# A change to a kernel

A Trainium2 kernel in Tile. Each change is traced through the code before it is run; then its result is given, and at the end why.

## The inputs

From the reference program:

~~~python
D_MODEL = 2048
BATCH = 1
SEQ = 256
DEPTH = 2
CHUNK = 64
PE_DIM = 256
EPS = 1e-6
RNN_WIDTH = 2048
RNN_BLOCKS = 16
RNN_BLOCK = 128
CONV_WIDTH = 4
LRU_C = 8.0
ATT_HEADS = 16
HEAD_DIM = 128
KV_HEADS = 4
ATT_WIDTH = 2048
KV_WIDTH = 512
IDX_HEADS = 16
IDX_DIM = 64
TOPK_MAX = 256
Q_BLOCK = 128
N_BUCKETS = 32
MAX_DISTANCE = 128
SG_CHUNK = 128
SG_GROUPS = 16
SG_GROUP = 128
SG_WIDTH = 2048
EVEN_SPLITS = (RNN_WIDTH, RNN_WIDTH, ATT_WIDTH, KV_WIDTH, KV_WIDTH, ATT_WIDTH, IDX_HEADS * IDX_DIM, IDX_DIM, IDX_HEADS)
EVEN_IN = 2 * RNN_WIDTH + 2 * ATT_WIDTH + 2 * KV_WIDTH + IDX_HEADS * IDX_DIM + IDX_DIM + IDX_HEADS
ODD_IN = 3 * SG_WIDTH
N_EVEN = (DEPTH + 1) // 2
N_ODD = DEPTH // 2
kernel_name = 'hybrid_rglru_dsa_sgu_trunk'
_first_inputs = setup_inputs
~~~

The reference program's inputs, by name, type and shape:

~~~text
x: float32 [1, 256, 2048]
p: float32 [2, 1, 256, 256]
norm_gain: float32 [2, 2048]
rel_bias: float32 [32, 16]
even_w_in: float32 [1, 2048, 10320]
conv_w: float32 [1, 4, 2048]
conv_b: float32 [1, 2048]
lru_w_r: float32 [1, 16, 128, 128]
lru_b_r: float32 [1, 16, 128]
lru_w_i: float32 [1, 16, 128, 128]
lru_b_i: float32 [1, 16, 128]
lru_lambda: float32 [1, 2048]
q_norm: float32 [1, 128]
k_norm: float32 [1, 128]
even_w_out: float32 [1, 4096, 2048]
odd_w_in: float32 [1, 2048, 6144]
sg_ln_g: float32 [1, 2048]
sg_ln_b: float32 [1, 2048]
sg_w_s: float32 [1, 16, 128, 128]
sg_b_s: float32 [1, 16, 128]
odd_w_out: float32 [1, 2048, 2048]
pe_w: float32 [2, 256, 2048]
pe_gate_norm: float32 [2, 2048]
pe_w_gate: float32 [2, 2048, 2048]
~~~

## The kernel

This version passes the check below. Parts that the changes do not touch are left out, as marked.

~~~python
from collections import deque
from contextlib import ExitStack
import concourse.bass as bass
import concourse.tile as tile
from concourse import mybir
from concourse._compat import with_exitstack
import concourse._compat as _compat
def _quiet(msg, *args, **kwargs):
    pass
_compat.warn_once_per_call_stack = _quiet
_compat.log.warn_once_per_call_stack = _quiet
bass.log.warn_once_per_call_stack = _quiet
F32 = mybir.dt.float32
F32R = mybir.dt.float32r
AF = mybir.ActivationFunctionType
OP = mybir.AluOpType
AX = mybir.AxisListType
PSUM = bass.MemoryType.PSUM
DRAM = bass.MemoryType.DRAM
T = 256
D = 2048
KT = 16
PAIRS = 8
H = 16
KV = 4
IH = 16
EPS = 1e-6
IDX_SCALE = (64 ** -0.5) * (16 ** -0.5)
NEG = -1e30
OUT_OF_RANGE = -3.0e38
TAKEN = -3.4e38
TAKEN_ABOVE = -3.39e38
GELU_C = 0.7978845608028654
GELU_A = 0.044715
C_NG = 0
C_PG = 32
C_CW = 64
C_CB = 128
C_BR = 144
C_BI = 160
C_LAM = 176
C_QN = 192
C_KN = 193
C_ALL = 194
N_BUCKET_COLS = 384
LOADS_AHEAD = 5
class Kept(list):
    pass
class Chunk:
    def __init__(self, ap, cols, mm, half=False):
        self.ap, self.cols, self.mm, self.half = ap, cols, mm, half
        self.prev = self.next = self.raw = self.hl = None
        self.spawn = []
    def follows(self, prev):
        self.prev = prev
        if prev is not None:
            prev.next = self
class Trunk:
    def __init__(self, ctx, tc, a):
        self.tc, self.nc, self.a = tc, tc.nc, a
        pool = lambda name, bufs, **k: ctx.enter_context(tc.tile_pool(name=name, bufs=bufs, **k))
        self.const = pool("const", 1)
        self.small = pool("small", 4)
        self.wraw = pool("wraw", 14)
        self.whl = pool("whl", 4)
        self.buf = pool("buf", 56)
        self.ps = pool("ps", 8, space=PSUM)
        self.dram = pool("dram", 1, space=DRAM)
        self.chunks = []
        self.bg = []
        self.n = 0
        self.done = set()
    def name(self, s):
        self.n += 1
        return f"{s}{self.n}"
    def t(self, shape=(128, 512), dt=F32, name="t"):
        return self.buf.tile(list(shape), dt, tag="b", name=self.name(name))
    def sm(self, shape, name="s"):
        return self.small.tile(shape, F32, tag="s" + "x".join(map(str, shape)), name=self.name(name))
    def kept(self, shape, name="c"):
        return self.const.tile(list(shape), F32, name=self.name(name))
    def pa(self, name="pa"):
        return self.ps.tile([128, 512], F32, tag="a", name=self.name(name))
    def pg(self, name="pg"):
        return self.ps.tile([128, 512], F32, tag="a", name=self.name(name))
    def spawn(self, gen, delay=0):
        self.bg.append([delay, gen])
    def advance(self):
        for e in list(self.bg):
            if e[0] > 0:
                e[0] -= 1
                continue
            try:
                step = next(e[1])
                e[0] = (step or 1) - 1
            except StopIteration:
                self.bg.remove(e)
    def until(self, *keys):
        while not all(k in self.done for k in keys):
            yield
    def wl(self):
        i = self.wnext
        self.wnext += 1
        return [self.a["w"][i, :, o:o + 1024] for o in (0, 1024)]
    def issue_load(self, j):
        c = self.chunks[j]
        if c.prev is None:
            c.raw = self.wraw.tile([128, 1024], F32, tag="raw", name=self.name("raw"))
            self.nc.sync.dma_start(c.raw[:, :c.cols], c.ap)
    def issue_split(self, j):
        nc = self.nc
        c = self.chunks[j]
        raw = c.raw[:, :c.cols]
        hi = self.whl.tile([128, 1024], F32R, tag="hi", name=self.name("hi"))
        lo = self.whl.tile([128, 1024], F32R, tag="lo", name=self.name("lo"))
        nc.scalar.activation(hi[:, :c.cols], raw, AF.Copy)
        self.last_lo = nc.vector.tensor_tensor(lo[:, :c.cols], raw, hi[:, :c.cols].bitcast(F32), op=OP.subtract)
        c.hl = (hi, lo)
        if c.next is not None:
            c.next.raw = c.raw
            nc.gpsimd.dma_start(c.raw, c.next.ap, accum_op=OP.add)
    def feed(self, j, ahead=2):
        while self.next_split < len(self.chunks) and self.next_split <= j + ahead:
            while self.next_load < len(self.chunks) and self.next_load <= self.next_split + LOADS_AHEAD:
                self.issue_load(self.next_load)
                self.next_load += 1
            self.issue_split(self.next_split)
            self.next_split += 1
    def unit(self, aps, acts, post, n=512, nk=KT, bank=None):
        st = {}
        bank = bank or self.pg
        def mm(c):
            def f(hi, lo):
                if c == 0:
                    st["ps"] = [bank(), bank()]
                xs = acts()
                for t in range(2):
                    ts = slice(t * 128, (t + 1) * 128)
                    ps = st["ps"][t][:, :n]
                    for k in range(2):
                        kt = c * 2 + k
                        xh, xl = xs[kt // 2]
                        wh, wl = hi[:, k * n:(k + 1) * n], lo[:, k * n:(k + 1) * n]
                        xh, xl = xh[:, kt % 2, ts], xl[:, kt % 2, ts]
                        self.nc.tensor.matmul(ps, xh, wh, start=(kt == 0), stop=False)
                        self.nc.tensor.matmul(ps, xh, wl, start=False, stop=False)
                        self.last_mm = self.nc.tensor.matmul(ps, xl, wh, start=False, stop=(kt == nk - 1))
                if c == nk // 2 - 1:
                    post(st["ps"])
            return f
        return [Chunk(aps[c], 2 * n, mm(c)) for c in range(nk // 2)]
    def wunit(self, acts, post):
        return self.unit(sum((self.wl() for _ in range(4)), []), acts, post)
    def put(self, *lists):
        for x in lists:
            self.chunks += x
    def spair(self, p, acts, sums, post):
        nc = self.nc
        blk = lambda b, c: self.a["w7"][p, b, c]
        st = {}
        x = lambda par, t: lambda j, i: acts()[j][i][:, par, t * 128:(t + 1) * 128]
        z = lambda n: lambda j, i: sums()[j][i][:, n]
        def first(b):
            if st.get(b) is None:
                st[b] = self.pg(b)
                return True
            return False
        def mm(b, a, c):
            def f(hi, lo):
                new = first(b)
                for k in range(2):
                    j = 2 * c + k
                    wh, wl = hi[:, k * 512:(k + 1) * 512], lo[:, k * 512:(k + 1) * 512]
                    ah, al = a(j, 0), a(j, 1)
                    nc.tensor.matmul(st[b], ah, wh, start=new and k == 0, stop=False, skip_group_check=True)
                    nc.tensor.matmul(st[b], al, wh, start=False, stop=False, skip_group_check=True)
                    self.last_mm = nc.tensor.matmul(st[b], ah, wl, start=False, stop=(c == 3 and k == 1),
                                                    skip_group_check=True)
                if c == 3:
                    after[b].pop(0)()
            return f
        def z_p1():
            st["p1"] = self.t(name="p1")
            nc.scalar.activation(st["p1"], st["Z"], AF.Copy)
        def z_p2():
            st["c11"] = self.t(name="c11")
            nc.scalar.activation(st["c11"], st["Z"], AF.Copy)
        def v_p5():
            st["c22"] = self.t(name="c22")
            nc.vector.tensor_tensor(st["c22"], st["V"], st["p1"], op=OP.add)
        def u_p6():
            c = st["c12"] = self.t(name="c12")
            nc.vector.tensor_tensor(c, st["U"], st["p1"], op=OP.add)
            nc.vector.scalar_tensor_tensor(c, st["V"], -1.0, c, op0=OP.mult, op1=OP.subtract)
        def u_p7():
            nc.vector.scalar_tensor_tensor(st["c22"], st["U"], -1.0, st["c22"], op0=OP.mult, op1=OP.subtract)
            post[1](Kept([st["c12"], st["c22"]]))
        def u_p4():
            nc.vector.tensor_tensor(st["p1"], st["U"], st["p1"], op=OP.add)
            post[0](Kept([st["c11"], st["p1"]]))
        after = {"Z": [z_p1, z_p2], "V": [v_p5, lambda: None], "U": [u_p6, u_p7, u_p4]}
        out, chains = [], {}
        for b, w, chain, a in (("Z", 0, 0, x(0, 0)), ("Z", 2, 1, x(1, 0)), ("V", 1, 0, z(1)), ("V", 3, 2, z(3)),
                               ("U", 3, 0, z(2)), ("U", 1, 2, z(0)), ("U", 2, 0, x(1, 1))):
            for c in range(4):
                q = Chunk(blk(w, c), 1024, mm(b, a, c), half=c % 2 == 0)
                q.follows(chains.get((chain, c)))
                chains[chain, c] = q
                out.append(q)
        return out
    def zip(self, cs, ss):
        cs, out = list(cs), []
        for i, q in enumerate(ss):
            out.append(q)
            if i % 2 and cs:
                out.append(cs.pop(0))
        self.chunks += out + cs
    def sums(self, pt, g):
        nc = self.nc
        xe = self.t([128, T], name="xe")
        nc.scalar.activation(xe, pt[:, 0], AF.Copy, scale=g[:, 0:1])
        a11, a21 = xe[:, 0:128], xe[:, 128:256]
        a12, a22 = pt[:, 1, 0:128], pt[:, 1, 128:256]
        s = self.t([128, 4, 128], name="s")
        nc.vector.scalar_tensor_tensor(s[:, 1], a22, g[:, 1:2], a21, op0=OP.mult, op1=OP.subtract)
        nc.vector.tensor_tensor(s[:, 0], a11, a21, op=OP.subtract)
        nc.vector.scalar_tensor_tensor(s[:, 3], a12, g[:, 1:2], a11, op0=OP.mult, op1=OP.subtract)
        nc.vector.scalar_tensor_tensor(s[:, 2], s[:, 1], -1.0, a11, op0=OP.mult, op1=OP.subtract)
        nc.vector.tensor_tensor(s[:, 3], s[:, 1], s[:, 3], op=OP.subtract)
        return s
    def split(self, src, gain=None, scale=None):
        nc = self.nc
        hi = self.t(src.shape, F32R, "xh")
        lo = self.t(src.shape, F32R, "xl")
        if gain is not None:
            for s in range(2):
                g = gain[:, s:s + 1]
                nc.scalar.activation(hi[:, s], src[:, s], AF.Copy, scale=g)
                nc.vector.scalar_tensor_tensor(lo[:, s], src[:, s], g, hi[:, s].bitcast(F32),
                                               op0=OP.mult, op1=OP.subtract)
        elif scale is not None:
            nc.scalar.activation(hi, src, AF.Copy, scale=scale)
            nc.vector.scalar_tensor_tensor(lo, src, scale, hi.bitcast(F32), op0=OP.mult, op1=OP.subtract)
        else:
            nc.scalar.activation(hi, src, AF.Copy)
            nc.vector.tensor_tensor(lo, src, hi.bitcast(F32), op=OP.subtract)
        return hi, lo
    def fm(self, a0, a1, name="fm"):
        pt = self.pa(name)
        with self.tc.issue_after(self.last_mm.ins):
            for k in range(2):
                for t, x in ((0, a0), (1, a1)):
                    self.nc.tensor.transpose(pt[:, k * T + t * 128:k * T + (t + 1) * 128],
                                             x[:, k * 128:(k + 1) * 128], self.ident)
        return pt.rearrange("p (a b) -> p a b", a=2)
    def rms(self, ss, key):
        nc = self.nc
        m = self.sm([128, 2])
        nc.vector.tensor_reduce(m, ss, axis=AX.X, op=OP.add)
        nc.vector.tensor_scalar(m, m, 1.0 / D, EPS, op0=OP.mult, op1=OP.add)
        r = self.kept([128, 4], "r" + key)
        nc.gpsimd.tensor_tensor(r[:, 0:2], m, self.mhalf[:, 0:2], op=OP.pow)
        nc.gpsimd.tensor_scalar(r[:, 2:4], r[:, 0:2], 0.5, None, op0=OP.mult)
        self.r[key] = r
        self.done.add("r" + key)
    def rt(self, key, t):
        return self.r[key][:, t:t + 1]
    def rth(self, key, t):
        return self.r[key][:, 2 + t:3 + t]
    def consts(self):
        nc, a = self.nc, self.a
        self.cols = self.kept([128, C_ALL], "cols")
        nc.sync.dma_start(self.cols, a["cols"])
        self.ident = self.kept([128, 128], "ident")
        nc.gpsimd.dma_start(self.ident, a["ident"])
        self.mhalf = self.kept([128, 8], "mhalf")
        nc.gpsimd.memset(self.mhalf, -0.5)
        warm = self.kept([128, 8], "warm")
        nc.scalar.activation(warm, self.mhalf, AF.Tanh)
        self.r = {}
    def bias_table(self):
        nc, a = self.nc, self.a
        rel = self.kept([32, H], "rel")
        nc.gpsimd.dma_start(rel, a["rel_bias"])
        oh = self.kept([32, N_BUCKET_COLS], "oh")
        nc.gpsimd.dma_start(oh, a["onehot"])
        yield 4
        ps = self.pa("bt")
        with self.tc.issue_after(self.last_mm.ins):
            nc.tensor.matmul(ps[:H, :N_BUCKET_COLS], rel, oh, start=True, stop=True)
        sb = self.t([H, N_BUCKET_COLS], name="bt")
        nc.scalar.activation(sb, ps[:H, :N_BUCKET_COLS], AF.Copy)
        bd = self.bias_d = self.dram.tile([H, 128, 512], F32, name="bias_d")
        yield
        nc.scalar.dma_start(bass.AP(tensor=bd.tensor, offset=bd.offset, ap=[[128 * 512, H], [513, 128], [1, 383]]),
                            sb[:, None, :383].to_broadcast([H, 128, 383]))
        self.done.add("bias")
    def lru_params(self):
        nc = self.nc
        lam = self.cols[:, C_LAM:C_LAM + 16]
        sm = lambda: self.kept([128, 16], "lp")
        ab, e, w, w2, acc, den = sm(), sm(), sm(), sm(), sm(), sm()
        self.sp2, self.spm4 = sm(), sm()
        self.hbr, self.hbi = sm(), sm()
        nc.vector.scalar_tensor_tensor(ab, lam, -1.0, lam, op0=OP.mult, op1=OP.max)
        nc.vector.tensor_scalar(self.hbr, self.cols[:, C_BR:C_BR + 16], 0.5, None, op0=OP.mult)
        nc.vector.tensor_scalar(self.hbi, self.cols[:, C_BI:C_BI + 16], 0.5, None, op0=OP.mult)
        nc.scalar.activation(e, ab, AF.Exp, scale=-1.0)
        nc.vector.tensor_scalar(den, e, 2.0, None, op0=OP.add)
        nc.vector.reciprocal(den, den)
        nc.vector.tensor_tensor(w, e, den, op=OP.mult)
# ... lines 312 to 409 left out
    def evac(self, ps, key, name):
        out = []
        for t in range(2):
            x = ps[t] if isinstance(ps, Kept) else self.t(name=name)
            self.nc.scalar.activation(x, ps[t], AF.Copy, scale=self.rt(key, t))
            out.append(x)
        return out
    def head_sums(self, xs, ss):
        sq = self.t([128, 128], name="sq")
        for t in range(2):
            for h in range(4):
                x = xs[t][:, h * 128:(h + 1) * 128]
                self.nc.vector.scalar_tensor_tensor(sq, x, 1.0, x, op0=OP.mult, op1=OP.mult, accum_out=ss[:, t, h:h + 1])
    def flat(self, x):
        return x.rearrange("p a b -> p (a b)")
# ... lines 425 to 429 left out
        ss = self.sm([128, 2, 4])
# ... lines 431 to 450 left out
    def v_task(self, ps):
        self.v = self.evac(ps, "x", "v")
        self.done.add("v")
        yield
# ... lines 455 to 458 left out
        ss = self.sm([128, 2, 4])
# ... lines 460 to 480 left out
        nc.gpsimd.dma_start(bt, bass.AP(tensor=bd.tensor, offset=bd.offset + h0 * 128 * 512 + 127,
                                        ap=[[512, 128], [128 * 512, 2], [1, T]]))
# ... lines 483 to 495 left out
        parts = ((0, 256, 1), (256, 384, 0))
# ... lines 497 to 544 left out
    def gb_task(self, g, ps):
        nc = self.nc
        out = []
        for t in range(2):
            th = self.t(name="gb")
            nc.scalar.activation(th, ps[t], AF.Tanh, scale=self.rth("x", t))
            nc.vector.scalar_tensor_tensor(th, th, 1.0, ps[t], op0=OP.add, op1=OP.mult)
            out.append(th)
        self.sgb[g] = out
        self.done.add(f"gb{g}")
        yield
# ... lines 556 to 570 left out
    def xa_task(self, c, ps):
# ... lines 572 to 574 left out
        st = [None, None]
# ... lines 576 to 585 left out
        for p, (a0, d, ti) in enumerate(st):
            j = 2 * c + p
            h = self.t([128, 2, T], name="hs")
            for s in range(2):
                nc.vector.tensor_tensor_scan(h[:, s], a0[:, s], d[:, s], 0.0, op0=OP.mult, op1=OP.add)
# ... lines 591 to 594 left out
    def lru_gates(self, j, xa, st, p):
        nc = self.nc
        col = lambda c: self.cols[:, c:c + 1]
        w = self.t([128, 4, 128], name="lw")
        nc.gpsimd.dma_start(w, self.a["lru_w"][j])
        xc = self.t([128, 2, T], name="xc")
        for s in range(2):
            f = 2 * j + s
            nc.scalar.activation(xc[:, s], xa[:, s], AF.Identity, bias=col(C_CB + f), scale=col(C_CW + 48 + f))
        for s in range(2):
            f = 2 * j + s
            for k in (1, 2, 3):
                nc.vector.scalar_tensor_tensor(xc[:, s, k:], xa[:, s, :T - k], col(C_CW + (3 - k) * 16 + f),
                                               xc[:, s, k:], op0=OP.mult, op1=OP.add)
        wh, wl = self.split(w)
        yield
        xh, xl = self.split(xc)
        yield 2
        th = []
        for gate, b in ((0, self.hbr), (1, self.hbi)):
            pg = self.pa("gate")
            x = self.t([128, 2, T], name="tg")
            for s in range(2):
                g, o = gate * 2 + s, pg[:, s * T:(s + 1) * T]
                nc.tensor.matmul(o, wh[:, g], xh[:, s], start=True, stop=False)
                nc.tensor.matmul(o, wh[:, g], xl[:, s], start=False, stop=False)
                nc.tensor.matmul(o, wl[:, g], xh[:, s], start=False, stop=True)
            for s in range(2):
                f = 2 * j + s
                nc.scalar.activation(x[:, s], pg[:, s * T:(s + 1) * T], AF.Tanh, bias=b[:, f:f + 1], scale=0.5)
            th.append(x)
        yield
        tr, ti = th
# ... lines 628 to 636 left out
        nc.vector.tensor_scalar(a0, d, -1.0, 1.0, op0=OP.mult, op1=OP.add)
        nc.vector.scalar_tensor_tensor(d, d, 2.0, d, op0=OP.subtract, op1=OP.mult)
        nc.vector.tensor_scalar(d, d, 0.0, -0.25, op0=OP.min, op1=OP.mult)
        st[p] = (a0, d, ti)
    def squares(self, h, key, c, t):
        if c == 0 and t == 0:
            self.ss[key] = self.kept([128, 2, 4], "ss")
        j = self.t(name="junk")
        self.nc.scalar.activation(j, h, AF.Square, accum_out=self.ss[key][:, t, c:c + 1])
    def to_acts(self, hs, c, key, gain_col):
        for p in range(2):
            j = 2 * c + p
            o = p * T
            g = self.cols[:, gain_col + 2 * j:gain_col + 2 * j + 2]
            pt = self.fm(hs[0][:, o:o + T], hs[1][:, o:o + T], "ht")
            self.hs.setdefault(key, {})[j] = self.split(pt, g)
            if key in self.summed:
                self.spawn(self.sums_task(key, j, self.sums(pt, g)))
        for t in range(2):
            self.squares(hs[t], key, c, t)
        if c == 3:
            self.rms(self.ss[key], key)
    def sums_task(self, key, j, s):
        self.ssum.setdefault(key, {})[j] = self.split(s)
        yield
    def load_x(self, c, name="xr"):
        xs = []
        for t in range(2):
            x = self.t(name=name)
            self.nc.sync.dma_start(x, self.a["x"][t * 128:(t + 1) * 128, c * 512:(c + 1) * 512])
            xs.append(x)
        return xs
    def add_x_task(self, c, ps):
        xs = self.load_x(c)
        yield
        for t in range(2):
            self.nc.vector.tensor_tensor(xs[t], ps[t], xs[t], op=OP.add)
        self.h[c] = xs
    def add_h_task(self, c, layer, ps):
        if layer == 1:
            self.h[c] = []
            for t in range(2):
                h = self.t(name="hr")
                nc = self.nc
                nc.sync.dma_start(h, self.hd[c, t])
                self.h[c].append(h)
            yield
        hs = self.h[c]
        for t in range(2):
            self.nc.vector.tensor_tensor(hs[t], ps[t], hs[t], op=OP.add)
        self.to_acts(hs, c, f"g{layer}", C_PG + 16 * layer)
        yield
    def gate_task(self, c, layer, ps):
        nc = self.nc
        yield from self.until(f"rg{layer}")
        key = f"g{layer}"
        e = self.e.pop((layer, c))
        hs = self.h[c]
        last = layer == 1 and c == 3
        step = 256 if last else 512
        for t in range(2):
            z = self.t(name="z")
            for o in range(0, 512, step):
                s = slice(o, o + step)
                nc.scalar.activation(z[:, s], ps[t][:, s], AF.Tanh, scale=self.rth(key, t))
                nc.vector.scalar_tensor_tensor(z[:, s], z[:, s], 1.0, e[t][:, s], op0=OP.add, op1=OP.mult)
                nc.vector.scalar_tensor_tensor(hs[t][:, s], z[:, s], 0.5, hs[t][:, s], op0=OP.mult, op1=OP.add)
                if layer == 1:
                    nc.sync.dma_start(self.a["out"][t * 128:(t + 1) * 128, c * 512 + o:c * 512 + o + step], hs[t][:, s])
        if layer == 0:
            for t in range(2):
                self.hd[c, t] = self.dram.tile([128, 512], F32, name=self.name("hd"))
                nc.sync.dma_start(self.hd[c, t], hs[t])
            self.to_acts(hs, c, "o", C_NG + 16)
            del self.h[c]
        yield
    def load_p(self, layer):
        p = self.t([128, 2, T], name="p")
        self.nc.gpsimd.dma_start(p, self.a["pT"][layer])
        yield 2
        self.pT[layer] = {0: self.split(p)}
    def gelu2(self, xs):
        nc = self.nc
        ys = []
        for x in xs:
            y = self.t(name="ge")
            nc.scalar.activation(y, x, AF.Square)
            nc.vector.scalar_tensor_tensor(y, y, 1.0 / GELU_A, x, op0=OP.add, op1=OP.mult)
            ys.append(y)
            yield
        for x, y in zip(xs, ys):
            nc.scalar.activation(y, y, AF.Tanh, scale=GELU_C * GELU_A)
            nc.vector.scalar_tensor_tensor(x, y, 1.0, x, op0=OP.add, op1=OP.mult)
            yield
    def ov_task(self, c, ps):
        nc = self.nc
        yield from self.until("ro")
        if not self.st:
            self.st = [self.kept([128, 4, 6], "bn") for t in range(2)]
        vs = self.evac(ps, "o", "v")
        yield from self.gelu2(vs)
        for t in range(2):
            nc.vector.bn_stats(self.st[t][:, c], vs[t])
            self.ov[c, t] = vs[t]
        yield
        if len(self.ov) == 8:
            yield from self.ln()
    def ln(self):
        nc = self.nc
        mv, sc = [], []
        for t in range(2):
            m = self.sm([128, 2])
            nc.vector.bn_aggr(m, self.flat(self.st[t]))
            v = self.sm([128, 2])
            nc.vector.tensor_scalar(v[:, 0:1], m[:, 1:2], 0.25, EPS, op0=OP.mult, op1=OP.add)
            nc.gpsimd.tensor_tensor(v[:, 1:2], v[:, 0:1], self.mhalf[:, 0:1], op=OP.pow)
            nc.vector.tensor_scalar(v[:, 1:2], v[:, 1:2], 0.5, None, op0=OP.mult)
            mv.append(m)
            sc.append(v)
        yield
        for c in range(4):
            g = self.t(name="lng")
            b = self.t(name="lnb")
            for x, src in ((g, "ln_g"), (b, "ln_b")):
                ap = self.a[src]
                nc.gpsimd.dma_start(x, bass.AP(tensor=ap.tensor, offset=ap.offset + c * 512, ap=[[0, 128], [1, 512]]))
            yield
            for t in range(2):
                v = self.ov[c, t]
                nc.vector.scalar_tensor_tensor(v, v, mv[t][:, 0:1], g, op0=OP.subtract, op1=OP.mult)
                nc.vector.scalar_tensor_tensor(v, v, sc[t][:, 1:2], b, op0=OP.mult, op1=OP.add)
                yield
            self.done.add(f"vn{c}")
    def odd_params(self):
        nc, a = self.nc, self.a
        self.bs = self.kept([128, 16], "bs")
        nc.gpsimd.dma_start(self.bs, a["b_s"])
        self.ws = []
        for i in range(4):
            w = self.t([128, 4, 128], name="ws")
            nc.gpsimd.dma_start(w, a["wsT"][i])
            nc.gpsimd.memset(w[64:128, :, 0:64], 0.0)
            self.ws.append(w)
            yield
    def ou_task(self, c, ps):
        us = self.evac(ps, "o", "u")
        yield from self.gelu2(us)
        self.u[c] = us
        self.done.add(f"u{c}")
    def mix_task(self, c):
        nc = self.nc
        yield from self.until(f"vn{c}", f"u{c}")
        for t in range(2):
            pm = self.pa("mix")
            for i in range(4):
                s = slice(i * 128, (i + 1) * 128)
                nc.tensor.matmul(pm[:, s], self.ws[c][:, i], self.ov[c, t][:, s], start=True, stop=True)
            u = self.u[c][t]
            for i in range(4):
                s = slice(i * 128, (i + 1) * 128)
                g = 4 * c + i
                nc.vector.scalar_tensor_tensor(u[:, s], pm[:, s], self.bs[:, g:g + 1], u[:, s], op0=OP.add, op1=OP.mult)
            yield
        self.done.add(f"mix{c}")
    def og_task(self, c, ps):
        nc = self.nc
        ys = []
        yield from self.until(f"mix{c}")
        for t in range(2):
            y = self.t(name="og")
            nc.scalar.activation(y, ps[t], AF.Tanh, scale=self.rth("o", t))
            nc.vector.scalar_tensor_tensor(y, y, 1.0, ps[t], op0=OP.add, op1=OP.mult)
            nc.vector.scalar_tensor_tensor(y, y, self.rt("o", t), self.u[c][t], op0=OP.mult, op1=OP.mult)
            ys.append(y)
        for p in range(2):
            o = p * T
            self.y[2 * c + p] = self.split(self.fm(ys[0][:, o:o + T], ys[1][:, o:o + T], "yt"), scale=0.25)
        yield
    def post(self, task, *args, delay=0):
        return lambda ps: self.spawn(task(*args, ps), delay)
    def gate_layer(self, layer):
        for c in range(4):
            self.put(self.unit([self.a["pe_w"][layer, c]], lambda: self.pT[layer],
                               lambda ps, c=c: self.e.__setitem__((layer, c), ps), nk=2, bank=self.pa))
            self.put(self.wunit(lambda: self.hs[f"g{layer}"], self.post(self.gate_task, c, layer)))
    def program(self):
        nc, a = self.nc, self.a
        self.wnext = 0
        self.next_load = self.next_split = 0
        self.rq, self.sgb, self.yb, self.sga, self.ya, self.ss = {}, {}, {}, {}, {}, {}
        self.h, self.hs, self.pT, self.e, self.ov, self.u, self.y = {}, {}, {}, {}, {}, {}, {}
        self.st = None
        self.xs, self.ssum, self.summed, self.hd = {}, {}, {"o"}, {}
        xs = lambda: self.xs
        for i in range(3):
            self.put(self.unit([a["idx_w"][i, :, o * 736:(o + 1) * 736] for o in range(8)], xs,
                               self.post(self.idx_task, i), n=368))
        wu = lambda acts, task, *args: self.put(self.wunit(acts, self.post(task, *args)))
        wu(xs, self.k_task)
        wu(xs, self.v_task)
        for g in range(4):
            wu(xs, self.q_task, g)
            wu(xs, self.gb_task, g)
        for c in range(4):
            wu(xs, self.xa_task, c)
            wu(xs, self.ga_task, c)
        for c in range(4):
            wu(lambda: self.yb, self.add_x_task, c)
        for c in range(4):
            wu(lambda: self.ya, self.add_h_task, c, 0)
        self.chunks[-8].spawn.append(lambda: self.load_p(0))
        self.gate_layer(0)
        hs, so = lambda: self.hs["o"], lambda: self.ssum["o"]
        ou = [self.wunit(hs, self.post(self.ou_task, c)) for c in range(2)]
        og = [self.wunit(hs, self.post(self.og_task, c)) for c in range(4)]
        pair = lambda p, task, c: self.spair(p, hs, so, [self.post(task, c), self.post(task, c + 1)])
        for c in range(4):
            og[0][0].spawn.append(lambda c=c: self.mix_task(c))
        ou[1][0].spawn.append(self.odd_params)
        self.put(ou[0][:6])
        self.zip(ou[0][6:] + ou[1] + og[0], pair(0, self.ov_task, 0) + pair(1, self.ov_task, 2) + pair(2, self.ou_task, 2))
        self.put(*og[1:])
        n = len(self.chunks)
        for c in range(4):
            wu(lambda: self.y, self.add_h_task, c, 1)
        self.chunks[n + 8].spawn.append(lambda: self.load_p(1))
        self.gate_layer(1)
        x = []
        def load_xt(j):
            t = self.t([128, 2, T], name="x")
            nc.sync.dma_start(t, a["xT"][:, 2 * j:2 * j + 2])
            x.append(t)
        with self.tc.manual_schedule():
            self.consts()
            self.issue_load(0)
            load_xt(0)
            self.issue_load(1)
# ... lines 874 to 878 left out
            for j in range(PAIRS):
                g = self.cols[:, C_NG + 2 * j:C_NG + 2 * j + 2]
                if j in (0, 1, 3):
                    self.feed(-1, {0: 1, 1: 2, 3: 3}[j])
                self.xs[j] = self.split(x[j], g)
        def x_norm():
            for c in range(4):
                for t, v in enumerate(self.load_x(c, "xn")):
                    if t == 0:
                        self.squares(v, "x", c, t)
                    else:
                        nc.vector.scalar_tensor_tensor(v, v, 1.0, v, op0=OP.mult, op1=OP.mult,
                                                       accum_out=self.ss["x"][:, t, c:c + 1])
                yield
            self.rms(self.ss["x"], "x")
        self.spawn(x_norm(), 8)
        self.spawn(self.bias_table(), 8)
        for j in range(len(self.chunks)):
            if j == 96:
                with self.tc.issue_after(self.last_lo.ins):
                    self.lru_params()
            c = self.chunks[j]
            for mk in c.spawn:
                self.spawn(mk())
            self.feed(j)
            c.mm(*c.hl)
            if not c.half:
                self.advance()
        while self.bg:
            self.advance()
@with_exitstack
def trunk(ctx, tc, a):
    Trunk(ctx, tc, a).program()
def _buckets():
    import numpy as np
    large = ((8, 8), (12, 9), (16, 10), (23, 11), (32, 12), (46, 13), (64, 14), (91, 15))
    oh = np.zeros((32, N_BUCKET_COLS), np.float32)
    for m in range(N_BUCKET_COLS):
        rel = m - 255
        n = abs(rel)
        b = n if n < 8 else [v for lo, v in large if n >= lo][-1]
        oh[b + (16 if rel > 0 else 0), m] = 1.0
    return oh
def _layout(i):
    import numpy as np
    c = lambda v: np.ascontiguousarray(np.asarray(v))
    def tm(w):
        n = w.shape[1] // 512
        return w.reshape(4, 4, 128, n, 512).transpose(3, 0, 2, 1, 4).reshape(n * 4, 128, 2048)
    colsf = lambda v: np.asarray(v).reshape(-1, 128).T
    we = np.asarray(i["even_w_in"])[0]
    wo = np.asarray(i["even_w_out"])[0]
    od = np.asarray(i["odd_w_in"])[0]
    oo = np.asarray(i["odd_w_out"])[0]
    wg = np.asarray(i["pe_w_gate"])
    o = np.cumsum([0, 2048, 2048, 2048, 512, 512, 2048, 1024, 64, 16])
    xa, ga, q, k, v, gb, iq, ik, iw = (we[:, o[n]:o[n + 1]] for n in range(9))
    parts = [tm(k), tm(v)]
    for b in range(4):
        s = slice(512 * b, 512 * (b + 1))
        parts += [tm(q[:, s]), tm(gb[:, s])]
    for b in range(4):
        s = slice(512 * b, 512 * (b + 1))
        parts += [tm(xa[:, s]), tm(ga[:, s])]
    ov, ou, og = od[:, 2048:4096], od[:, :2048], od[:, 4096:]
    parts += [tm(wo[2048:]), tm(wo[:2048]), tm(wg[0]), tm(ou[:, :1024]), tm(og), tm(oo), tm(wg[1])]
    seven = lambda w: w.reshape(4, 2, 2, 128, 2, 512).transpose(2, 4, 0, 3, 1, 5).reshape(4, 4, 128, 1024)
    w7 = np.stack([seven(w) for w in (ov[:, :1024], ov[:, 1024:], ou[:, 1024:])])
    idx = np.concatenate([ik, iw, iq], axis=1).reshape(KT, 128, 3, 368).transpose(2, 1, 0, 3).reshape(3, 128, KT * 368)
    pe = np.asarray(i["pe_w"]).reshape(2, 2, 128, 4, 512).transpose(0, 3, 2, 1, 4).reshape(2, 4, 128, 1024)
    cols = np.concatenate([colsf(i["norm_gain"]), colsf(i["pe_gate_norm"]), colsf(np.asarray(i["conv_w"])[0]),
                           colsf(i["conv_b"]), colsf(i["lru_b_r"]), colsf(i["lru_b_i"]), colsf(i["lru_lambda"]),
                           colsf(i["q_norm"]), colsf(i["k_norm"])], axis=1)
    lw = np.stack([np.asarray(i["lru_w_r"])[0], np.asarray(i["lru_w_i"])[0]]).reshape(2, PAIRS, 2, 128, 128)
    lw = lw.transpose(1, 3, 0, 2, 4).reshape(PAIRS, 128, 4, 128)
    wsT = np.asarray(i["sg_w_s"])[0].reshape(4, 4, 128, 128).transpose(0, 3, 1, 2)
    return {
        "w": np.concatenate(parts, axis=0),
        "w7": c(w7),
        "idx_w": c(idx),
        "pe_w": c(pe),
        "cols": c(cols),
        "lru_w": c(lw),
        "wsT": c(wsT),
        "b_s": c(np.asarray(i["sg_b_s"])[0].T),
        "ln_g": c(np.asarray(i["sg_ln_g"])[0]),
        "ln_b": c(np.asarray(i["sg_ln_b"])[0]),
        "rel_bias": c(i["rel_bias"]),
        "x": c(np.asarray(i["x"])[0]),
        "xT": c(np.asarray(i["x"])[0].reshape(T, KT, 128).transpose(2, 1, 0)),
        "pT": c(np.asarray(i["p"])[:, 0].reshape(2, T, 2, 128).transpose(0, 3, 2, 1)),
        "ident": np.eye(128, dtype=np.float32),
        "onehot": _buckets(),
    }
def kernel(**inputs):
    import numpy as np
    import concourse.bacc as bacc
    from concourse.bass_utils import run_bass_kernel_spmd
    nc = bacc.Bacc("TRN2", target_bir_lowering=False, num_devices=1)
    arrays = _layout(inputs)
    a = {k: nc.dram_tensor("in_" + k, list(v.shape), F32, kind="ExternalInput").ap() for k, v in arrays.items()}
    a["out"] = nc.dram_tensor("out", [T, D], F32, kind="ExternalOutput").ap()
    with tile.TileContext(nc) as tc:
        trunk(tc, a)
    r = run_bass_kernel_spmd(nc, [{"in_" + k: v for k, v in arrays.items()}], core_ids=[0])
    return np.asarray(r.results[0]["out"]).reshape(1, T, D)
~~~

## The check

Each version is built for the chip and then run in the instruction-level simulator with its race detector on. The run must end, and the outputs must be finite and agree with the reference within bounds. A version can fail by a data race, a semaphore race, a deadlock, NaN or inf, wrong values, a read of memory that it has not written, or a refusal by the build. The simulator fills memory that was never written with NaN and refuses most reads of bytes that still belong to an earlier tile. Tile gives a tile its slot at its first write; tiles of one tag take their slots in the order in which the code first writes them, while other ready work may be reordered; a deadlock over slots is found when the kernel is built.

## Change 1, to the kernel above

~~~diff
--- before.py
+++ after.py
@@ -44,6 +44,7 @@
 C_ALL = 194
 N_BUCKET_COLS = 384
 LOADS_AHEAD = 5
+AHEAD = 3
 class Kept(list):
     pass
 class Chunk:
@@ -62,8 +63,8 @@
         self.const = pool("const", 1)
         self.small = pool("small", 4)
         self.wraw = pool("wraw", 14)
-        self.whl = pool("whl", 4)
-        self.buf = pool("buf", 56)
+        self.whl = pool("whl", 5)
+        self.buf = pool("buf", 52)
         self.ps = pool("ps", 8, space=PSUM)
         self.dram = pool("dram", 1, space=DRAM)
         self.chunks = []
@@ -119,19 +120,20 @@
         if c.next is not None:
             c.next.raw = c.raw
             nc.gpsimd.dma_start(c.raw, c.next.ap, accum_op=OP.add)
-    def feed(self, j, ahead=2):
+    def feed(self, j, ahead=AHEAD):
         while self.next_split < len(self.chunks) and self.next_split <= j + ahead:
             while self.next_load < len(self.chunks) and self.next_load <= self.next_split + LOADS_AHEAD:
                 self.issue_load(self.next_load)
                 self.next_load += 1
             self.issue_split(self.next_split)
             self.next_split += 1
-    def unit(self, aps, acts, post, n=512, nk=KT, bank=None):
+    def unit(self, aps, acts, post, n=512, nk=KT, bank=None, order=None):
         st = {}
         bank = bank or self.pg
+        order = order or list(range(nk // 2))
         def mm(c):
             def f(hi, lo):
-                if c == 0:
+                if c == order[0]:
                     st["ps"] = [bank(), bank()]
                 xs = acts()
                 for t in range(2):
@@ -142,15 +144,15 @@
                         xh, xl = xs[kt // 2]
                         wh, wl = hi[:, k * n:(k + 1) * n], lo[:, k * n:(k + 1) * n]
                         xh, xl = xh[:, kt % 2, ts], xl[:, kt % 2, ts]
-                        self.nc.tensor.matmul(ps, xh, wh, start=(kt == 0), stop=False)
+                        self.nc.tensor.matmul(ps, xh, wh, start=(c == order[0] and k == 0), stop=False)
                         self.nc.tensor.matmul(ps, xh, wl, start=False, stop=False)
-                        self.last_mm = self.nc.tensor.matmul(ps, xl, wh, start=False, stop=(kt == nk - 1))
-                if c == nk // 2 - 1:
+                        self.last_mm = self.nc.tensor.matmul(ps, xl, wh, start=False, stop=(c == order[-1] and k == 1))
+                if c == order[-1]:
                     post(st["ps"])
             return f
-        return [Chunk(aps[c], 2 * n, mm(c)) for c in range(nk // 2)]
-    def wunit(self, acts, post):
-        return self.unit(sum((self.wl() for _ in range(4)), []), acts, post)
+        return [Chunk(aps[c], 2 * n, mm(c)) for c in order]
+    def wunit(self, acts, post, order=None):
+        return self.unit(sum((self.wl() for _ in range(4)), []), acts, post, order=order)
     def put(self, *lists):
         for x in lists:
             self.chunks += x
@@ -189,30 +191,36 @@
             st["c22"] = self.t(name="c22")
             nc.vector.tensor_tensor(st["c22"], st["V"], st["p1"], op=OP.add)
         def u_p6():
-            c = st["c12"] = self.t(name="c12")
-            nc.vector.tensor_tensor(c, st["U"], st["p1"], op=OP.add)
-            nc.vector.scalar_tensor_tensor(c, st["V"], -1.0, c, op0=OP.mult, op1=OP.subtract)
+            st["c12"] = self.t(name="c12")
+            nc.vector.tensor_tensor(st["c12"], st["U"], st["p1"], op=OP.add)
+        def v_p3():
+            nc.vector.scalar_tensor_tensor(st["c12"], st["V"], -1.0, st["c12"], op0=OP.mult, op1=OP.subtract)
         def u_p7():
             nc.vector.scalar_tensor_tensor(st["c22"], st["U"], -1.0, st["c22"], op0=OP.mult, op1=OP.subtract)
             post[1](Kept([st["c12"], st["c22"]]))
         def u_p4():
             nc.vector.tensor_tensor(st["p1"], st["U"], st["p1"], op=OP.add)
             post[0](Kept([st["c11"], st["p1"]]))
-        after = {"Z": [z_p1, z_p2], "V": [v_p5, lambda: None], "U": [u_p6, u_p7, u_p4]}
+        after = {"Z": [z_p1, z_p2], "V": [v_p5, v_p3], "U": [u_p6, u_p7, u_p4]}
         out, chains = [], {}
-        for b, w, chain, a in (("Z", 0, 0, x(0, 0)), ("Z", 2, 1, x(1, 0)), ("V", 1, 0, z(1)), ("V", 3, 2, z(3)),
-                               ("U", 3, 0, z(2)), ("U", 1, 2, z(0)), ("U", 2, 0, x(1, 1))):
+        for b, w, chain, a in (("Z", 0, 0, x(0, 0)), ("V", 1, 0, z(1)), ("Z", 2, 1, x(1, 0)), ("U", 3, 0, z(2)),
+                               ("V", 3, 2, z(3)), ("U", 1, 2, z(0)), ("U", 2, 0, x(1, 1))):
             for c in range(4):
                 q = Chunk(blk(w, c), 1024, mm(b, a, c), half=c % 2 == 0)
                 q.follows(chains.get((chain, c)))
                 chains[chain, c] = q
                 out.append(q)
         return out
-    def zip(self, cs, ss):
-        cs, out = list(cs), []
+    def zip(self, cs, pairs):
+        cs, ss = list(cs), []
+        for i, p in enumerate(pairs):
+            ss += p[:24] if i == 0 else p[4:24]
+            ss += (pairs[i + 1][:4] if i + 1 < len(pairs) else [None] * 3) + p[24:]
+        out = []
         for i, q in enumerate(ss):
-            out.append(q)
-            if i % 2 and cs:
+            if q is not None:
+                out.append(q)
+            if (q is None or i % 2) and cs:
                 out.append(cs.pop(0))
         self.chunks += out + cs
     def sums(self, pt, g):
@@ -684,6 +692,7 @@
         hs = self.h[c]
         for t in range(2):
             self.nc.vector.tensor_tensor(hs[t], ps[t], hs[t], op=OP.add)
+        yield
         self.to_acts(hs, c, f"g{layer}", C_PG + 16 * layer)
         yield
     def gate_task(self, c, layer, ps):
@@ -707,6 +716,7 @@
             for t in range(2):
                 self.hd[c, t] = self.dram.tile([128, 512], F32, name=self.name("hd"))
                 nc.sync.dma_start(self.hd[c, t], hs[t])
+            yield
             self.to_acts(hs, c, "o", C_NG + 16)
             del self.h[c]
         yield
@@ -754,12 +764,12 @@
             mv.append(m)
             sc.append(v)
         yield
-        for c in range(4):
+        for c in (2, 3, 0, 1):
             g = self.t(name="lng")
             b = self.t(name="lnb")
             for x, src in ((g, "ln_g"), (b, "ln_b")):
                 ap = self.a[src]
-                nc.gpsimd.dma_start(x, bass.AP(tensor=ap.tensor, offset=ap.offset + c * 512, ap=[[0, 128], [1, 512]]))
+                nc.sync.dma_start(x, bass.AP(tensor=ap.tensor, offset=ap.offset + c * 512, ap=[[0, 128], [1, 512]]))
             yield
             for t in range(2):
                 v = self.ov[c, t]
@@ -786,6 +796,7 @@
     def mix_task(self, c):
         nc = self.nc
         yield from self.until(f"vn{c}", f"u{c}")
+        yield
         for t in range(2):
             pm = self.pa("mix")
             for i in range(4):
@@ -808,6 +819,7 @@
             nc.vector.scalar_tensor_tensor(y, y, 1.0, ps[t], op0=OP.add, op1=OP.mult)
             nc.vector.scalar_tensor_tensor(y, y, self.rt("o", t), self.u[c][t], op0=OP.mult, op1=OP.mult)
             ys.append(y)
+        yield
         for p in range(2):
             o = p * T
             self.y[2 * c + p] = self.split(self.fm(ys[0][:, o:o + T], ys[1][:, o:o + T], "yt"), scale=0.25)
@@ -831,7 +843,7 @@
         for i in range(3):
             self.put(self.unit([a["idx_w"][i, :, o * 736:(o + 1) * 736] for o in range(8)], xs,
                                self.post(self.idx_task, i), n=368))
-        wu = lambda acts, task, *args: self.put(self.wunit(acts, self.post(task, *args)))
+        wu = lambda acts, task, *args, **kw: self.put(self.wunit(acts, self.post(task, *args), **kw))
         wu(xs, self.k_task)
         wu(xs, self.v_task)
         for g in range(4):
@@ -847,18 +859,18 @@
         self.chunks[-8].spawn.append(lambda: self.load_p(0))
         self.gate_layer(0)
         hs, so = lambda: self.hs["o"], lambda: self.ssum["o"]
-        ou = [self.wunit(hs, self.post(self.ou_task, c)) for c in range(2)]
-        og = [self.wunit(hs, self.post(self.og_task, c)) for c in range(4)]
+        ou = [self.wunit(hs, self.post(self.ou_task, c)) for c in range(4)]
+        og = [self.wunit(hs, self.post(self.og_task, c)) for c in (2, 3)]
         pair = lambda p, task, c: self.spair(p, hs, so, [self.post(task, c), self.post(task, c + 1)])
+        ou[1][0].spawn.append(self.odd_params)
+        self.put(ou[0][:6])
+        self.zip(ou[0][6:] + ou[1] + ou[2] + ou[3], [pair(0, self.ov_task, 0), pair(1, self.ov_task, 2)])
         for c in range(4):
             og[0][0].spawn.append(lambda c=c: self.mix_task(c))
-        ou[1][0].spawn.append(self.odd_params)
-        self.put(ou[0][:6])
-        self.zip(ou[0][6:] + ou[1] + og[0], pair(0, self.ov_task, 0) + pair(1, self.ov_task, 2) + pair(2, self.ou_task, 2))
-        self.put(*og[1:])
+        self.zip(og[0] + og[1], [pair(2, self.og_task, 0)])
         n = len(self.chunks)
         for c in range(4):
-            wu(lambda: self.y, self.add_h_task, c, 1)
+            wu(lambda: self.y, self.add_h_task, c, 1, order=[4, 5, 6, 7, 2, 3, 0, 1])
         self.chunks[n + 8].spawn.append(lambda: self.load_p(1))
         self.gate_layer(1)
         x = []
@@ -941,9 +953,9 @@
         s = slice(512 * b, 512 * (b + 1))
         parts += [tm(xa[:, s]), tm(ga[:, s])]
     ov, ou, og = od[:, 2048:4096], od[:, :2048], od[:, 4096:]
-    parts += [tm(wo[2048:]), tm(wo[:2048]), tm(wg[0]), tm(ou[:, :1024]), tm(og), tm(oo), tm(wg[1])]
+    parts += [tm(wo[2048:]), tm(wo[:2048]), tm(wg[0]), tm(ou), tm(og[:, 1024:]), tm(oo), tm(wg[1])]
     seven = lambda w: w.reshape(4, 2, 2, 128, 2, 512).transpose(2, 4, 0, 3, 1, 5).reshape(4, 4, 128, 1024)
-    w7 = np.stack([seven(w) for w in (ov[:, :1024], ov[:, 1024:], ou[:, 1024:])])
+    w7 = np.stack([seven(w) for w in (ov[:, :1024], ov[:, 1024:], og[:, :1024])])
     idx = np.concatenate([ik, iw, iq], axis=1).reshape(KT, 128, 3, 368).transpose(2, 1, 0, 3).reshape(3, 128, KT * 368)
     pe = np.asarray(i["pe_w"]).reshape(2, 2, 128, 4, 512).transpose(0, 3, 2, 1, 4).reshape(2, 4, 128, 1024)
     cols = np.concatenate([colsf(i["norm_gain"]), colsf(i["pe_gate_norm"]), colsf(np.asarray(i["conv_w"])[0]),
~~~

### Trace

**1. The diff, hunk by hunk.**
- `AHEAD = 3`; pool `whl` goes from 4 to 5 slots per tag (`hi`, `lo`); pool `buf` (tag `b`) goes from 56 to 52; `feed` defaults to 3 ahead.
- `unit`/`wunit` take `order`, which sets the chunk order and the start, stop and bank-allocation points.
- `spair`: group order becomes Z0, V1, Z2, U3, V3, U1, U2. `c12` is finished in a new `v_p3`.
- `zip` takes a list of pairs, overlaps the first group of the next pair with the end of the current one, and has `None` places.
- `add_h_task`, `gate_task`, `mix_task`, `og_task` gain a `yield`.
- `ln` walks c = 2, 3, 0, 1 and loads through `nc.sync`.
- `program`: four `ou` units, two `og` units (c = 2, 3), pair 2 now serves `og_task` 0 and 1; the last `wu` has order 4,5,6,7,2,3,0,1.
- `_layout`: weights are repacked to match.

**2. SBUF total.** `hi` and `lo` are 4 KiB a partition each, so `whl` grows from 32 to 40 KiB. Tag `b` is 2 KiB a slot, so `buf` falls from 112 to 104 KiB. The sum is unchanged.

**3. Are five `whl` slots enough for three ahead?** At trip j, `feed(j)` issues the split of j+3 before `mm` j. Live then are j, j+1, j+2, j+3, four in all. Trip j-1's matmuls are already written. Five slots cover it. At startup `feed(-1, 3)` stops at split 2.

**4. Does `order` keep accumulation right?** For 4,5,6,7,2,3,0,1, chunk 4 allocates both banks and starts with k = 0. Chunk 1 with k = 1 stops and posts. `mm(c)` still pairs `aps[c]` with `xs[c]`. For the natural order, `c == order[0] and k == 0` is kt == 0, and the stop is kt == nk-1, as before.

**5. Does the new `spair` order change the algebra?** Chain 0 visits blocks 0, 1, 3, 2; chain 2 visits 3, 1; chain 1 only 2. Those are the former sequences. `z_p1` runs after Z0, then `v_p5` (c22 = V + p1), `z_p2`, `u_p6` (c12 = U + p1), `v_p3` (c12 = -V - c12, with V complete), `u_p7`, `u_p4`. Every value is made before its reader, and `post[1]` follows `v_p3`.

**6. Are `ssum["o"]` entries there when V1 comes sooner?** Let G be the last chunk of the layer-0 gate. `gate_task(3)` yields at G, `to_acts` runs at G+1, and `sums_task` fills j = 6, 7 at G+2. `ou[0][:6]` occupies G+1 to G+6, so pair 0 begins at G+7. The keys exist.

**7. `zip` by hand, first call.** `cs` = 2 + 24 = 26 chunks. `ss` = 24 + 4 + 4 + 20 + 3 + 4 = 59 places. Odd indices 1, 3, ..., 51 give 26 pops, so `cs` is empty after index 51 and the `None` places at 52 to 54 add nothing. Index 51 is U1, c = 3 of pair 1 (`u_p7`), followed by the last chunk of `ou[3]`. Then come U2's four chunks, ending in `u_p4`. All four `ou` units are therefore posted before pair 1 ends.

**8. `wraw`.** Open chains hold at most 4 + 4 raws and the load window at most 6, for 14. Chain 2 closes its entries in U1 before the next pair's Z0 heads are split. It fits.

**9. Do 52 slots of tag `b` hold what is live when pair 1 ends?** Count the tiles whose last reader is written later:
- `hs["o"]`: `self.split(pt, g)` for 8 j, hi and lo: 16. `og` units and pair 2 still read them.
- `ssum["o"]`: `self.split(s)` for 8 j, hi and lo: 16. Pair 2 takes `z(1)`, `z(2)`, `z(3)`, and `z(0)` last in U1.
- `self.ws`: four tiles from `odd_params`, spawned at `ou[1][0]`, last read in `mix_task`: 4.
- `ov`: c11, p1, c12, c22 of pairs 0 and 1, kept in place by `evac` on a `Kept`: 8.
- `u`: `evac` allocates two for each of four `ou_task`s: 8. `ou_task(3)` evacuates on the advance after `u_p7`, so all are written.

The total is 16 + 16 + 4 + 8 + 8 = 52, every slot.

**10. What is first written next?** On the advance after `u_p4`, `ov_task(2)` enters `gelu2` and does `y = self.t(name="ge")`, then `nc.scalar.activation(y, x, AF.Square)`. That is a 53rd tile, even if every earlier `ge` has been released. Shortly after, pair 2's `z_p1` wants `p1`, a 54th or later.

**11. Can any of the 52 be released without that tile?** Question by group:
- `ov` and `ws` go only after `mix_task`, which waits for `vn{c}`. `ln` starts only at `len(self.ov) == 8`, after `ov_task(2)` finishes its gelu, and `ln` also needs `lng` and `lnb` of tag `b`.
- `u` goes only after `mix` and `og_task`.
- `ssum` needs pair 2's U1. U1 writes bank U after `u_p6` reads it; `u_p6` writes `c12`, a later tile of the same tag, and reads `p1`. V3 and Z2 are blocked likewise behind `v_p5` and `z_p1`.
- `hs` is read in pair 2 up to U2, behind the same chain.

Reordering ready matmuls such as V1 frees nothing, because each `ssum` tile keeps its `z(0)` reader. First writes within the tag keep code order, so no later tile can pass `ge`. The cycle is closed.

**12. Does the same count fit the earlier code?** There `ou` 2 and 3 came from pair 2, so the standing set at the end of pair 1 was 16 + 16 + 4 + 8 + 4 = 48. Pair 2's four tiles were themselves the missing `u` tiles, reaching 52 against 56 slots, with room for `ge` and `lng`/`lnb`. The change adds four standing `u` tiles before pair 2's four and removes four slots.

**13. Remaining places.** The `ln` load on `nc.sync` is a plain F32 copy, legal there. `_layout` puts `tm(ou)` and `tm(og[:, 1024:])` in the order `wl()` is called, and `w7[2]` holds `og[:, :1024]`. `og_task` for c = 0, 1 with a `Kept` reads SBUF tiles by `ps[t]`, which is legal. The left-out lines act in the even layer and cannot free the tiles of step 9.

**14. Forecast.** The arithmetic, weights and `whl` slots hold. The slot shortage in `buf` depends on no timing: 52 tiles stand while the 53rd is needed to release any. The build should report a slot deadlock on tag `b` in the odd layer, before any value can be compared.

Verdict before the run: it deadlocks (chance of passing: 4 in 100).

### Result

The version deadlocked.

~~~text
DeadlockException: Deadlock detected!
Tile ge1783_8432 (needed by I-8433, InstActivation from kernel.py::733) is waiting for a slot of tag 'b' of pool 'buf' (bufs=52); all of that tag's slots are held by c111592_7505, c111727_8151, c121611_7594, c121746_8242, c221573_7412, c221705_8053, p11546_7306, p11669_7871, u1550_7326, u1551_7328, u1630_7695, u1631_7697, u1708_8073, u1709_8075, u1781_8428, u1782_8430, ws1567_7387, ws1574_7416, ws1577_7435, ws1583_7460, xh1348_6415, xh1353_6434, xh1365_6473, xh1367_6477, xh1400_6644, xh1405_6663, xh1416_6701, xh1418_6705, xh1451_6872, xh1456_6891, xh1467_6929, xh1469_6933, xh1502_7100, xh1507_ [cut]
Tile raw1908_9032 (needed by I-9033, InstDMACopy from kernel.py::110) is waiting for a slot of tag 'raw' of pool 'wraw' (bufs=14); all of that tag's slots are held by raw1767_8359, raw1770_8377, raw1777_8407, raw1784_8435, raw1841_8703, raw1851_8756, raw1854_8769, raw1859_8795, raw1864_8817, raw1868_8831, raw1872_8855, raw1876_8884, raw1889_8949, raw1905_9020.
Tile hi1855_8771 (needed by I-8773, InstActivation from kernel.py::117) is waiting for a slot of tag 'hi' of pool 'whl' (bufs=5); all of that tag's slots are held by hi1834_8661, hi1836_8671, hi1842_8705, hi1844_8715, hi1852_8758.
If the tiles on a line above must be live at the same time, raise bufs= for their tag or give some of them another tag.
  line 993, in kernel: with tile.TileContext(nc) as tc:
~~~

## Trying a fix

Steps 9 to 11 found it: `ge1783` waits in `buf` (52), held full. A repair must supply slots. Loading `ws` in `mix_task` removes four standing tiles; 13 `raw` slots, with `LOADS_AHEAD` 4, fund two `b` slots, and load distance stays j+7.

~~~diff
--- before.py
+++ after.py
@@ -44,5 +44,5 @@
 C_ALL = 194
 N_BUCKET_COLS = 384
-LOADS_AHEAD = 5
+LOADS_AHEAD = 4
 AHEAD = 3
 class Kept(list):
@@ -63,7 +63,7 @@
         self.const = pool("const", 1)
         self.small = pool("small", 4)
-        self.wraw = pool("wraw", 14)
+        self.wraw = pool("wraw", 13)
         self.whl = pool("whl", 5)
-        self.buf = pool("buf", 52)
+        self.buf = pool("buf", 54)
         self.ps = pool("ps", 8, space=PSUM)
         self.dram = pool("dram", 1, space=DRAM)
@@ -782,11 +782,5 @@
         self.bs = self.kept([128, 16], "bs")
         nc.gpsimd.dma_start(self.bs, a["b_s"])
-        self.ws = []
-        for i in range(4):
-            w = self.t([128, 4, 128], name="ws")
-            nc.gpsimd.dma_start(w, a["wsT"][i])
-            nc.gpsimd.memset(w[64:128, :, 0:64], 0.0)
-            self.ws.append(w)
-            yield
+        yield
     def ou_task(self, c, ps):
         us = self.evac(ps, "o", "u")
@@ -797,4 +791,7 @@
         nc = self.nc
         yield from self.until(f"vn{c}", f"u{c}")
+        w = self.t([128, 4, 128], name="ws")
+        nc.gpsimd.dma_start(w, self.a["wsT"][c])
+        nc.gpsimd.memset(w[64:128, :, 0:64], 0.0)
         yield
         for t in range(2):
@@ -802,5 +799,5 @@
             for i in range(4):
                 s = slice(i * 128, (i + 1) * 128)
-                nc.tensor.matmul(pm[:, s], self.ws[c][:, i], self.ov[c, t][:, s], start=True, stop=True)
+                nc.tensor.matmul(pm[:, s], w[:, i], self.ov[c, t][:, s], start=True, stop=True)
             u = self.u[c][t]
             for i in range(4):
~~~

Standing tiles fall to 48. Pair 2's `p1` and `c22`, `lng`, `lnb` and one `ws` bring the count to 53 of 54. Chained raws (at most 8) plus the load window (at most 5) need at most 13. The space total is unchanged at 200 KiB for these three pools. The remaining risk is a later fault in layer 1 or the PSUM banks, or left-out startup lines that rely on the load window; these look unlikely. Chance of passing: 83 in 100.

The patched version passed the check.

The run confirms that the fault is gone for the check; the patched version was not run on a chip. The patch cures it, and keeps five `whl` slots and the new unit order. It gives up the early `ws` loads and one `raw` slot. "load distance stays j+7" is false against change 1, where 3+5 gave j+8. No hunk was tested alone, and the run does not show the peak of 53.

## Why change 1 failed

By the stated rules of the check, tiles of one tag are first written in code order, so a full tag needs one tile whose last reader depends on no later tile of that tag. Before the change `ou` 2 and 3 came from pair 2 and used its own four tiles, and `buf` had 56 slots. The `raw` and `hi` lines are likely consequences of the stall.

On a chip. The build stops while the instructions are being ordered, so no program exists and nothing reaches a chip.

The trace in hindsight. The forecast was right, and step 9 decided it: 16+16+4+8+8 = 52.

Step 10 is false in "That is a 53rd tile", said of the `ge` of `ov_task(2)`. The 53rd comes sooner: `ou_task(3)` writes its two `u` tiles and then `ge1783` in the same advance, as the names `u1781`, `u1782` and `ge1783` show, and by the order of step 7 that advance comes before `u_p4`. Step 9 likewise places the evacuation of `ou_task(3)` one advance too early: the advance after `u_p7` is in the trip of U1, c = 3, and `ou_task(3)` is posted only in the next trip. Its count is unaffected. Step 11's cycle still holds, since `ov_task(2)` comes later in the tag.

Steps 7 and 12 also hold.

The doubts of steps 3 and 8 on `whl` and `wraw` are not settled by the `hi` and `raw` lines alone. The patched version builds with 5 `whl` slots, and with 13 in `wraw` for a load window one shorter.

To carry over. When a change moves work between units or shrinks a shared tag, add up the tiles still awaiting a later reader at the moment the next tile of that tag is first written. If they fill the tag, check that at least one can be released without that tile or any later tile of the tag.
